# SSD head groups run in pairs with pinned TensorE order, one PSUM tile for the token transposes, and parameter loads moved to the SP queue

A Trainium2 kernel in Tile, reviewed for correctness before it was run.

## The reference

~~~python
import jax, jax.numpy as jnp
from jax import lax
import numpy as np
D_MODEL = 2048
BATCH = 1
SEQ = 256
DEPTH = 1
DEC_BATCH = 1
DEC_SEQ = 32
PAST_LEN = 512
CHUNK = 64
D_POOL = 1024
POOL_WINDOWS = (2, 4, 8, 16)
N_POOL_GROUPS = 4
POOL_GROUP = D_POOL // N_POOL_GROUPS
POOL_HIST = max(POOL_WINDOWS) - 1
D_SSD = 2048
SSD_HEAD_DIM = 64
SSD_HEADS = D_SSD // SSD_HEAD_DIM
SSD_GROUPS = 2
HEADS_PER_GROUP = SSD_HEADS // SSD_GROUPS
D_STATE = 128
SSD_CONV = 4
CONV_DIM = D_SSD + 2 * SSD_GROUPS * D_STATE
D_MIX = D_POOL + D_SSD
D_IN_PROJ = D_POOL + D_SSD + CONV_DIM + SSD_HEADS
D_FF = 5632
FFN_CONV = 3
EPS = 1e-6
kernel_name = "pool_ssd_hybrid_streaming_step"
def rmsnorm(x, g):
    xf = x.astype(jnp.float32)
    y = xf * lax.rsqrt(jnp.mean(xf * xf, axis=-1, keepdims=True) + EPS)
    return (y * g.astype(jnp.float32)).astype(x.dtype)
def causal_dwconv(x, hist, w, b):
    k = w.shape[0]
    s = x.shape[1]
    ext = jnp.concatenate([hist.astype(x.dtype), x], axis=1)
    out = ext[:, 0:s] * w[0]
    for i in range(1, k):
        out = out + ext[:, i:i + s] * w[i]
    return out + b, ext[:, -(k - 1):]
def pool_mixer(u, hist, pos, w_pool, pool_scale):
    s = u.shape[1]
    ext = jnp.concatenate([hist.astype(u.dtype), u], axis=1)
    cs = jnp.cumsum(ext.astype(jnp.float32), axis=1)
    cs = jnp.pad(cs, ((0, 0), (1, 0), (0, 0)))
    end = cs[:, POOL_HIST + 1:]
    means = []
    for gi, w in enumerate(POOL_WINDOWS):
        sl = slice(gi * POOL_GROUP, (gi + 1) * POOL_GROUP)
        start = cs[:, POOL_HIST + 1 - w:POOL_HIST + 1 - w + s, sl]
        cnt = jnp.minimum(pos + 1, w).astype(jnp.float32)[None, :, None]
        means.append((end[..., sl] - start) / cnt)
    mean = jnp.concatenate(means, axis=-1)
    d = (mean - u.astype(jnp.float32)).astype(u.dtype)
    d = d.reshape(u.shape[0], s, N_POOL_GROUPS, POOL_GROUP)
    y = jnp.einsum('bsgc,gcd->bsgd', d, w_pool).reshape(u.shape)
    return y * pool_scale, ext[:, -POOL_HIST:]
def ssd_scan(xh, dt, A, Bm, Cm, D, h0):
    b, s = xh.shape[0], xh.shape[1]
    q = min(CHUNK, s)
    c = s // q
    G, J, P, N = SSD_GROUPS, HEADS_PER_GROUP, SSD_HEAD_DIM, D_STATE
    xc = (xh * dt[..., None]).reshape(b, c, q, G, J, P)
    Bc = Bm.reshape(b, c, q, G, N)
    Cc = Cm.reshape(b, c, q, G, N)
    a = jnp.moveaxis((dt * A).reshape(b, c, q, G, J), 2, -1)
    acum = jnp.cumsum(a, axis=-1)
    diff = acum[..., :, None] - acum[..., None, :]
    causal = jnp.tril(jnp.ones((q, q), dtype=bool))
    lmat = jnp.exp(jnp.where(causal, diff, -jnp.inf))
    cb = jnp.einsum('bclgn,bcsgn->bcgls', Cc, Bc)
    y_diag = jnp.einsum('bcgls,bcgjls,bcsgjp->bclgjp', cb, lmat, xc)
    decay_states = jnp.exp(acum[..., -1:] - acum)
    states = jnp.einsum('bclgn,bcgjl,bclgjp->bcgjpn', Bc, decay_states, xc)
    chunk_decay = jnp.exp(acum[..., -1])
    def step(h, inp):
        dec, st = inp
        return dec[..., None, None] * h + st, h
    h_last, h_prev = lax.scan(step, h0, (jnp.moveaxis(chunk_decay, 1, 0), jnp.moveaxis(states, 1, 0)))
    h_prev = jnp.moveaxis(h_prev, 0, 1)
    y_off = jnp.einsum('bclgn,bcgjpn,bcgjl->bclgjp', Cc, h_prev, jnp.exp(acum))
    y = (y_diag + y_off).reshape(b, s, G, J, P) + D[..., None] * xh
    return y, h_last
def ssd_mixer(z, xbc, dt_raw, conv_hist, h0, conv_w, conv_b, dt_bias, a_log, d_skip, norm_g):
    b, s = z.shape[0], z.shape[1]
    G, J, P, N = SSD_GROUPS, HEADS_PER_GROUP, SSD_HEAD_DIM, D_STATE
    xbc, new_conv = causal_dwconv(xbc, conv_hist, conv_w, conv_b)
    xbc = jax.nn.silu(xbc).astype(jnp.float32)
    xs = xbc[..., :D_SSD].reshape(b, s, G, J, P)
    Bm = xbc[..., D_SSD:D_SSD + G * N].reshape(b, s, G, N)
    Cm = xbc[..., D_SSD + G * N:].reshape(b, s, G, N)
    dt = jax.nn.softplus(dt_raw.astype(jnp.float32) + dt_bias.astype(jnp.float32)).reshape(b, s, G, J)
    A = -jnp.exp(a_log.astype(jnp.float32)).reshape(G, J)
    h0f = h0.astype(jnp.float32).reshape(b, G, J, P, N)
    y, h_last = ssd_scan(xs, dt, A, Bm, Cm, d_skip.astype(jnp.float32).reshape(G, J), h0f)
    y = y * jax.nn.silu(z.astype(jnp.float32)).reshape(b, s, G, J, P)
    yg = y.reshape(b, s, G, J * P)
    yg = yg * lax.rsqrt(jnp.mean(yg * yg, axis=-1, keepdims=True) + EPS)
    yg = yg * norm_g.astype(jnp.float32).reshape(G, J * P)
    y_out = yg.reshape(b, s, D_SSD).astype(z.dtype)
    return y_out, new_conv, h_last.reshape(b, SSD_HEADS, P, N).astype(h0.dtype)
def run_layer(x, pos, hist_pool, hist_sconv, h0, hist_fconv, p):
    xn = rmsnorm(x, p['norm_mix_pre'])
    proj = xn @ p['w_in']
    o1 = D_POOL
    o2 = o1 + D_SSD
    o3 = o2 + CONV_DIM
    u, z, xbc, dt_raw = proj[..., :o1], proj[..., o1:o2], proj[..., o2:o3], proj[..., o3:]
    y_pool, new_pool = pool_mixer(u, hist_pool, pos, p['w_pool'], p['pool_scale'])
    y_ssd, new_sconv, new_h = ssd_mixer(z, xbc, dt_raw, hist_sconv, h0, p['ssd_conv_w'], p['ssd_conv_b'],
                                        p['ssd_dt_bias'], p['ssd_a_log'], p['ssd_d'], p['ssd_norm'])
    mix = jnp.concatenate([y_pool, y_ssd], axis=-1) @ p['w_out']
    x = x + rmsnorm(mix, p['norm_mix_post'])
    hn = rmsnorm(x, p['norm_ffn_pre'])
    up = hn @ p['w_up']
    up, new_fconv = causal_dwconv(up, hist_fconv, p['ffn_conv_w'], p['ffn_conv_b'])
    gate, val = up[..., :D_FF], up[..., D_FF:]
    f = (jax.nn.silu(gate) * val) @ p['w_down']
    x = x + rmsnorm(f, p['norm_ffn_post'])
    return x, new_pool, new_sconv, new_h, new_fconv
def setup_inputs(seed: int = 0) -> dict:
    key = jax.random.key(seed)
    ks = jax.random.split(key, 32)
    f32 = jnp.float32
    nrm = lambda k, shape, sc: jax.random.normal(k, shape, f32) * sc
    gain = lambda k, shape: 1.0 + 0.1 * jax.random.normal(k, shape, f32)
    dt0 = jnp.exp(jax.random.uniform(ks[10], (DEPTH, SSD_HEADS), f32, np.log(1e-3), np.log(1e-1)))
    return {
        "x_prompt": nrm(ks[0], (BATCH, SEQ, D_MODEL), 1.0),
        "x_sample": nrm(ks[1], (DEC_BATCH, DEC_SEQ, D_MODEL), 1.0),
        "cache_pool": nrm(ks[2], (DEPTH, DEC_BATCH, POOL_HIST, D_POOL), 1.0),
        "state_ssd_conv": nrm(ks[3], (DEPTH, DEC_BATCH, SSD_CONV - 1, CONV_DIM), 1.0),
        "state_ssd": nrm(ks[4], (DEPTH, DEC_BATCH, SSD_HEADS, SSD_HEAD_DIM, D_STATE), 0.1),
        "state_ffn_conv": nrm(ks[5], (DEPTH, DEC_BATCH, FFN_CONV - 1, 2 * D_FF), 1.0),
        "norm_mix_pre": gain(ks[6], (DEPTH, D_MODEL)),
        "w_in": nrm(ks[7], (DEPTH, D_MODEL, D_IN_PROJ), D_MODEL ** -0.5),
        "w_pool": nrm(ks[8], (DEPTH, N_POOL_GROUPS, POOL_GROUP, POOL_GROUP), POOL_GROUP ** -0.5),
        "pool_scale": gain(ks[9], (DEPTH, D_POOL)),
        "ssd_conv_w": nrm(ks[11], (DEPTH, SSD_CONV, CONV_DIM), SSD_CONV ** -0.5),
        "ssd_conv_b": nrm(ks[12], (DEPTH, CONV_DIM), 0.02),
        "ssd_dt_bias": dt0 + jnp.log(-jnp.expm1(-dt0)),
        "ssd_a_log": jnp.log(jax.random.uniform(ks[13], (DEPTH, SSD_HEADS), f32, 1.0, 16.0)),
        "ssd_d": gain(ks[14], (DEPTH, SSD_HEADS)),
        "ssd_norm": gain(ks[15], (DEPTH, D_SSD)),
        "w_out": nrm(ks[16], (DEPTH, D_MIX, D_MODEL), D_MIX ** -0.5),
        "norm_mix_post": gain(ks[17], (DEPTH, D_MODEL)),
        "norm_ffn_pre": gain(ks[18], (DEPTH, D_MODEL)),
        "w_up": nrm(ks[19], (DEPTH, D_MODEL, 2 * D_FF), D_MODEL ** -0.5),
        "ffn_conv_w": nrm(ks[20], (DEPTH, FFN_CONV, 2 * D_FF), FFN_CONV ** -0.5),
        "ffn_conv_b": nrm(ks[21], (DEPTH, 2 * D_FF), 0.02),
        "w_down": nrm(ks[22], (DEPTH, D_FF, D_MODEL), D_FF ** -0.5),
        "norm_ffn_post": gain(ks[23], (DEPTH, D_MODEL)),
    }
def reference(x_prompt, x_sample, cache_pool, state_ssd_conv, state_ssd, state_ffn_conv,
              norm_mix_pre, w_in, w_pool, pool_scale, ssd_conv_w, ssd_conv_b, ssd_dt_bias,
              ssd_a_log, ssd_d, ssd_norm, w_out, norm_mix_post, norm_ffn_pre, w_up,
              ffn_conv_w, ffn_conv_b, w_down, norm_ffn_post):
    bp, sp = x_prompt.shape[0], x_prompt.shape[1]
    sd = x_sample.shape[1]
    dtp = x_prompt.dtype
    pos_p = jnp.arange(sp, dtype=jnp.int32)
    pos_s = PAST_LEN + jnp.arange(sd, dtype=jnp.int32)
    zp_pool = jnp.zeros((bp, POOL_HIST, D_POOL), dtp)
    zp_sconv = jnp.zeros((bp, SSD_CONV - 1, CONV_DIM), dtp)
    zp_h = jnp.zeros((bp, SSD_HEADS, SSD_HEAD_DIM, D_STATE), state_ssd.dtype)
    zp_fconv = jnp.zeros((bp, FFN_CONV - 1, 2 * D_FF), dtp)
    xp, xs = x_prompt, x_sample
    pool_p, pool_s, sconv_p, sconv_s, h_p, h_s, fconv_p, fconv_s = [], [], [], [], [], [], [], []
    for l in range(DEPTH):
        p = dict(norm_mix_pre=norm_mix_pre[l], w_in=w_in[l], w_pool=w_pool[l], pool_scale=pool_scale[l],
                 ssd_conv_w=ssd_conv_w[l], ssd_conv_b=ssd_conv_b[l], ssd_dt_bias=ssd_dt_bias[l],
                 ssd_a_log=ssd_a_log[l], ssd_d=ssd_d[l], ssd_norm=ssd_norm[l], w_out=w_out[l],
                 norm_mix_post=norm_mix_post[l], norm_ffn_pre=norm_ffn_pre[l], w_up=w_up[l],
                 ffn_conv_w=ffn_conv_w[l], ffn_conv_b=ffn_conv_b[l], w_down=w_down[l],
                 norm_ffn_post=norm_ffn_post[l])
        xp, a1, a2, a3, a4 = run_layer(xp, pos_p, zp_pool, zp_sconv, zp_h, zp_fconv, p)
        xs, b1, b2, b3, b4 = run_layer(xs, pos_s, cache_pool[l], state_ssd_conv[l], state_ssd[l],
                                       state_ffn_conv[l], p)
        pool_p.append(a1); sconv_p.append(a2); h_p.append(a3); fconv_p.append(a4)
        pool_s.append(b1); sconv_s.append(b2); h_s.append(b3); fconv_s.append(b4)
    return (xp, xs,
            jnp.stack(pool_p), jnp.stack(pool_s),
            jnp.stack(sconv_p), jnp.stack(sconv_s),
            jnp.stack(h_p), jnp.stack(h_s),
            jnp.stack(fconv_p), jnp.stack(fconv_s))
_drawn_inputs = setup_inputs
def setup_inputs(seed=0):
    import zlib
    import numpy as np
    out = dict(_drawn_inputs(seed))
    spreads = {}
    factors = {'ffn_conv_b': 3.462}
    for name, (base, spread) in spreads.items():
        noise = np.random.default_rng([zlib.crc32(name.encode()), seed]).standard_normal(out[name].shape)
        drawn = base * np.exp(spread * noise) if base else spread * noise
        out[name] = __import__('jax').numpy.asarray(drawn.astype(out[name].dtype))
    for name, factor in factors.items():
        out[name] = (out[name] * factor).astype(out[name].dtype)
    return out
~~~

## The kernel before

This version passed the check below.

Parts that the change does not touch are left out, as marked.

~~~python
from contextlib import ExitStack
import concourse.bass as bass
import concourse.tile as tile
from concourse import mybir
from concourse._compat import with_exitstack
from concourse.masks import make_identity
F32 = mybir.dt.float32
F32R = mybir.dt.float32r
AF = mybir.ActivationFunctionType
ALU = mybir.AluOpType
AX = mybir.AxisListType
PSUM = bass.MemoryType.PSUM
DRAM = bass.MemoryType.DRAM
P = 128
TC = {"schedule_with_timeline_sim": True}
D_MODEL = 2048
NP_ = 256
NS = 32
NT = NP_ + NS
D_POOL = 1024
D_SSD = 2048
CONV = 2560
HEADS = 32
D_FF = 5632
EPS = 1e-6
KD = D_MODEL // P
NX = D_SSD // P
NF = D_FF // P
NXC = CONV // P
NU = D_POOL // P
BLK = ((0, P), (P, P), (NP_, NS))
WINDOWS = (2, 4, 8, 16)
HALF = NF // 2
MW = 416
EVAC = 100
XS_RATE = (0, 0, 0, 1, 0, 1, 0, 1)
Z_RATE = (1, 0, 1, 0, 1, 1, 1, 0)
@with_exitstack
def body(
    ctx: ExitStack,
    tc: tile.TileContext,
    x_in,
    g0_in,
    par1_in,
    par2_in,
    hp_in,
    state_ssd,
    w_first,
    w_dt,
    w_in,
    w_pool,
# ... lines 52 to 62 left out
):
    nc = tc.nc
    act, dve, pool, pe, sp = nc.scalar, nc.vector, nc.gpsimd, nc.tensor, nc.sync
    const = ctx.enter_context(tc.tile_pool(name="const", bufs=1))
    wpool = ctx.enter_context(tc.tile_pool(name="wpool", bufs=4))
    shift = ctx.enter_context(tc.tile_pool(name="shift", bufs=1))
    shift_t = shift.tile([P, 32], F32, name="shift_t")
    apool = ctx.enter_context(tc.tile_pool(name="apool", bufs=16))
    bpool = ctx.enter_context(tc.tile_pool(name="bpool", bufs=20))
    acc_ps = ctx.enter_context(tc.tile_pool(name="acc_ps", bufs=5, space=PSUM))
    aux_ps = ctx.enter_context(tc.tile_pool(name="aux_ps", bufs=3, space=PSUM))
    dram = ctx.enter_context(tc.tile_pool(name="dram", bufs=1, space=DRAM))
    def aux(shape, name):
        return aux_ps.tile(shape, F32, tag="aux", name=name)
    def atile(name):
        return apool.tile([P, 2, NT], F32R, tag="a", name=name)
    def btile(name):
        return bpool.tile([P, NT], F32, tag="b", name=name)
    def split_from(a, src, scale=None):
        if scale is None:
            act.activation(a[:, 0, :], src, AF.Copy)
            dve.tensor_tensor(a[:, 1, :], src, a[:, 0, :].bitcast(F32), op=ALU.subtract)
        else:
            return (
                act.activation(a[:, 0, :], src, AF.Copy, scale=scale),
                dve.scalar_tensor_tensor(
                    a[:, 1, :], src, scale, a[:, 0, :].bitcast(F32), op0=ALU.mult, op1=ALU.subtract
                ),
            )
    def wtile(part, n, nc_):
        t = wpool.tile([P, 1024 + 64], F32R, tag=part, name="w" + part)
        return t[:, 58 : 58 + n * nc_].rearrange("p (k c) -> p k c", k=n)
    ahead = [0]
    def fetch_w(view, kb, nk, c0, nc_):
        raw = wpool.tile([P, nk, nc_], F32, tag="raw", name="raw")
        with tc.high_priority(offset=ahead[0]):
            sp.dma_start(out=raw, in_=view[:, c0 // 256, kb : kb + nk, :nc_])
        return raw
    def split_w(raw, kb, nk, nc_, after=()):
        out = []
        step = min(nk, 1024 // nc_)
        for k in range(0, nk, step):
            n = min(step, nk - k)
            hi = wtile("hi", n, nc_)
            lo = wtile("lo", n, nc_)
            with ExitStack() as order:
                order.enter_context(tc.high_priority(offset=ahead[0]))
                for ins in after:
                    order.enter_context(tc.issue_after(ins.ins))
                act.activation(hi, raw[:, k : k + n, :], AF.Copy)
                dve.tensor_tensor(lo, raw[:, k : k + n, :], hi.bitcast(F32), op=ALU.subtract)
            out.append([(kb + k + i, hi[:, i, :], lo[:, i, :]) for i in range(n)])
        return out
    def mm3(out, wh, wl, a, start, stop):
        pe.matmul(out, wh, a[:, 0, :], start=start, stop=False)
        pe.matmul(out, wh, a[:, 1, :], start=False, stop=False)
        pe.matmul(out, wl, a[:, 0, :], start=False, stop=stop)
    def project(view, groups, acts, ksplit, before=None, done=None, spare=0, hold=()):
        n_all = sum(-(-w // P) for _, w in groups)
        accs = [
            acc_ps.tile([P, NT], F32, tag="acc", name="acc") if m < n_all - spare else aux([P, NT], "acc_x")
            for m in range(n_all)
        ]
        k_first, k_last = ksplit[0][0], ksplit[-1][0] + ksplit[-1][1] - 1
        after = before(*ksplit[0]) if before else None
        for i, (kb, n) in enumerate(ksplit):
            raws = [fetch_w(view, kb, n, c0, w) for c0, w in groups]
            nxt = None
            if before and i + 1 < len(ksplit):
                nxt = before(*ksplit[i + 1])
            m0 = 0
            for raw, (c0, w) in zip(raws, groups):
                parts = split_w(raw, kb, n, w, ((after or ()) if m0 else ()) + (hold if i else ()))
                for q, part in enumerate(parts):
                    for m in range(w // P):
                        c = slice(m * P, (m + 1) * P)
                        for k, hi, lo in part:
                            mm3(accs[m0 + m], hi[:, c], lo[:, c], acts[k], k == k_first, k == k_last)
                        if done and i + 1 == len(ksplit) and q + 1 == len(parts):
                            done(m0 + m, accs[m0 + m])
                m0 += w // P
            after = nxt
        return accs
    def blocks_out(d, t, src, pool_):
        s = pool_.tile([P, NT], F32, tag="blocks", bufs=1, name="blocks")
        dve.transpose(s, src)
        dv = d[:, t * P : (t + 1) * P].rearrange("(j r) (i f) -> i r j f", r=32, f=32)
        for i in range(4):
            sp.dma_start(out=dv[i], in_=s[32 * i : 32 * (i + 1), :].rearrange("r (j f) -> r j f", f=32))
    K16 = [(0, 8), (8, 8)]
    ident = const.tile([P, P], F32, name="ident")
    make_identity(nc, ident)
    mean = const.tile([P, P], F32, name="mean")
    pool.memset(mean, 1.0 / D_MODEL)
    tri = const.tile([P, P], F32, name="tri")
    pool.memset(tri, 1.0)
    pool.affine_select(
        out=tri, in_=tri, pattern=[[1, P]], compare_op=ALU.is_ge, fill=0.0, base=0, channel_multiplier=-1
    )
    eps_t = const.tile([P, 1], F32, name="eps_t")
    pool.memset(eps_t, EPS)
    pool.memset(shift_t, 0.0)
    warm = const.tile([P, 1], F32, name="warm")
    tc.keep_in_program_order(act.activation(warm, eps_t, AF.Copy))
    rec = const.tile([P, 16], F32, name="rec")
    for t in range(16):
        pool.memset(rec[:, t : t + 1], 1.0 / (t + 1))
    NE = 4
    ebuf = []
    for i in range(NE):
        e = const.tile([P, 326], F32, name=f"ebuf{i}")
        pool.memset(e, 0.0)
        ebuf.append(e)
    NB = 60 + 48
    N1 = NB + 100 + 24 + NX
    par1 = const.tile([P, N1], F32, name="par1")
    pc = const.tile([P, 120], F32, name="pc")
    pf = const.tile([P, 6, NF * 2], F32, name="pf")
    hp = const.tile([HEADS, 2], F32, name="hp")
    pah = const.tile([P, 100], F32, name="pah")
    g_ssd = const.tile([P, NX], F32, name="g_ssd")
    g_mix_pre = const.tile([P, KD], F32, name="g0")
    rstd = const.tile([P, NT], F32, tag="spread", bufs=3, name="rstd")
    g_mix_post, g_ffn_pre, g_ffn_post = (par1[:, 60 + KD * i : 60 + KD * (i + 1)] for i in range(3))
    p_scale = par1[:, NB + 100 : NB + 108]
    dcol = par1[:, NB + 124 :]
    start = ExitStack()
    xin = start.enter_context(tc.tile_pool(name="xin", bufs=1))
    xT = xin.tile([P, KD, NT], F32, name="xT")
    wdt = xin.tile([P, KD, HEADS], F32, name="wdt")
    xsum = xin.tile([P, NT], F32, name="xsum")
    xn = []
    def input_tiles(kb, n):
        sp.dma_start(out=xT[:, kb : kb + n, :], in_=x_in[:, kb : kb + n, :])
    def input_squares(k):
        if k == 0:
            act.activation(xsum, xT[:, k, :], AF.Square)
        else:
            q = xin.tile([P, NT], F32, tag="xsq", bufs=4, name="xsq")
            act.activation(q, xT[:, k, :], AF.Square)
            pool.tensor_tensor(xsum, xsum, q, op=ALU.add)
    def root(o, p_, scale=1.0):
        act.activation(o, p_, AF.Sqrt, bias=eps_t[: p_.shape[0]], scale=scale)
        return dve.reciprocal(o, o)
    def input_rstd():
        p_ = aux([P, NT], "prs")
        pe.matmul(p_, mean, xsum, start=True, stop=True)
        root(rstd, p_)
    act.dma_start(out=g_mix_pre, in_=g0_in)
    input_tiles(0, 1)
    cut = []
    idle = aux([P, P], "idle")
    for i in range(9):
        tc.keep_in_program_order(pe.matmul(idle, mean, mean, start=True, stop=True))
    first = [acc_ps.tile([P, NT], F32, tag="acc", name="acc") if m < 5 else aux([P, NT], "acc_x") for m in range(6)]
    chunks = ((0, 1), (1, 1)) + tuple((k, 2) for k in range(2, KD, 2))
    x_with = {0: (1, 1), 1: (2, 2), 2: (4, 2), 4: (6, 3), 6: (9, 3), 8: (12, 4)}
    for kb, n in chunks:
        raw = wpool.tile([P, n, 768], F32, tag="raw", name="raw")
        sp.dma_start(out=raw, in_=w_first[:, kb : kb + n, :])
        if kb in x_with:
            input_tiles(*x_with[kb])
        if kb == 1:
            pool.dma_start(out=wdt, in_=w_dt)
        if kb == 2:
            pool.dma_start(out=par1, in_=par1_in)
            pool.dma_start(out=hp, in_=hp_in)
        if kb == 6:
            pool.dma_start(out=pc, in_=par2_in[:, :120])
            pool.dma_start(out=pf, in_=par2_in[:, 120:].rearrange("p (r t) -> p r t", r=6))
        for k in range(kb, kb + n):
            a = atile("xn")
            with ExitStack() as order:
                for ins in cut[k - 2] if k > 2 else ():
                    order.enter_context(tc.issue_after(ins.ins))
                split_from(a, xT[:, k, :], g_mix_pre[:, k : k + 1])
            xn.append(a)
            hi, lo = wtile("hi", 1, 768)[:, 0, :], wtile("lo", 1, 768)[:, 0, :]
            step = 256 if k == 0 else 768
            for c in range(0, 768, step):
# ... lines 243 to 245 left out
                )
            cut.append((w_hi, w_lo))
            for t in range(k - 1, k) if 0 < k < 9 else range(2 * k - 10, 2 * k - 8) if 8 < k < 13 else ():
                with tc.issue_after(cut[k - 1][0].ins):
                    input_squares(t)
            if k == 14:
                input_rstd()
            for m in range(6):
                c = slice(m * P, (m + 1) * P)
                mm3(first[m], hi[:, c], lo[:, c], a, k == 0, k == KD - 1)
    sel4 = const.tile([P, HEADS], F32, name="sel4")
    dve.tensor_reduce(sel4, ident.rearrange("p (q h) -> p h q", h=HEADS), axis=AX.X, op=ALU.add)
    dve.tensor_tensor(wdt, wdt, g_mix_pre.unsqueeze(2).broadcast_to([P, KD, HEADS]), op=ALU.mult)
    p_ = aux([P, NT], "pdt")
    for r in range(4):
        for q in range(4):
            k = 4 * q + r
            pe.matmul(p_[HEADS * q : HEADS * (q + 1), :], wdt[:, k, :], xT[:, k, :], start=r == 0, stop=r == 3)
    v4 = const.tile([P, NT], F32, tag="spread", bufs=3, name="v4")
    dve.tensor_tensor(v4, p_, rstd, op=ALU.mult)
    first_dt = aux([HEADS, NT], "pv")
    pe.matmul(first_dt, sel4, v4, start=True, stop=True)
    act.activation(pah, par1[:, NB : NB + 100], AF.Copy, scale=0.5)
    act.activation(g_ssd, par1[:, NB + 108 : NB + 124], AF.Copy, scale=0.5)
    ahead[0] = 200
    start.close()
    win = w_in
    O_Z, O_X = D_POOL, D_POOL + D_SSD
    mixer = ExitStack()
    mp = mixer.enter_context(tc.tile_pool(name="mixer", bufs=1))
    scan_one = mp.tile([HEADS, NT], F32, name="scan_one")
    pool.memset(scan_one, 1.0)
    for c in range(0, NT, 64):
        pool.memset(scan_one[:, c : c + 1], 0.0)
    id32 = ident[:HEADS, :HEADS]
    sc_stage = const.tile([P, 2, 3, NXC], F32, name="sc_stage")
    np_stage = const.tile([P, 2, 15, NU], F32, name="np_stage")
    hist_c = par1[:, 0:60].rearrange("p (r t) -> p r t", t=NXC)
    hist_u = pc.rearrange("p (r t) -> p r t", t=NU)
    cw = pah[:, 0:80].rearrange("p (r t) -> p r t", t=NXC)
    cb_ = pah[:, 80:100]
    n_conv = [0]
    more = [mp.tile([P, 326], F32, name=f"ebuf{NE + i}") for i in range(2)]
    for e in more:
        pool.memset(e, 0.0)
    def conv_in(i, p_):
        e = (ebuf + more)[n_conv[0] % (NE + 2)]
        n_conv[0] += 1
        with tc.high_priority(offset=EVAC):
            dve.tensor_tensor(e[:, 3:259], p_[:, :NP_], rstd[:, :NP_], op=ALU.mult)
            dve.tensor_tensor(e[:, 262:294], p_[:, NP_:], rstd[:, NP_:], op=ALU.mult)
        pool.tensor_copy(e[:, 259:262], hist_c[:, :, i])
        return e
    def conv_out(i, e, out):
        pool.tensor_copy(
            sc_stage[:, :, :, i], e[:, 256:326].rearrange("p (s c) -> p s c", c=35)[:, :, 0:3]
        )
        c = mp.tile([P, 291], F32, tag="conv", bufs=2, name="conv")
# ... lines 304 to 308 left out
        th = mp.tile([P, 291], F32, tag="tanh", bufs=2, name="tanh")
# ... lines 310 to 312 left out
    v = mp.tile([HEADS, NT], F32, tag="z", bufs=4, name="v")
    dve.tensor_scalar(v, first_dt, hp[:, 0:1], None, op0=ALU.add)
    bc_in = [conv_in(NX + i, first[i]) for i in range(4)]
    xs_in = {}
    def htile(name, n=NT, tag=None):
        return mp.tile([HEADS, n], F32, tag=tag or name, name=name, bufs={"z": 4}.get(tag, 2) if tag else 1)
# ... lines 319 to 321 left out
    den = htile("den", tag="sq")
    dve.tensor_scalar(den, e_, 2.0, None, op0=ALU.add)
    dve.reciprocal(den, den)
    dve.tensor_tensor(e_, e_, den, op=ALU.mult)
    s2 = htile("s2", tag="sq")
    dve.tensor_tensor(s2, e_, e_, op=ALU.mult)
    ser = htile("ser", tag="z")
    dve.tensor_scalar(ser, s2, 1.0 / 17, None, op0=ALU.mult)
    for k in range(15, 1, -2):
        dve.scalar_tensor_tensor(ser, ser, 1.0 / k, s2, op0=ALU.add, op1=ALU.mult)
    dve.scalar_tensor_tensor(ser, ser, 1.0, e_, op0=ALU.add, op1=ALU.mult)
    dve.tensor_scalar(v, v, 0.0, None, op0=ALU.max)
    dt = htile("dt", tag="gsum")
    dve.scalar_tensor_tensor(dt, ser, 2.0, v, op0=ALU.mult, op1=ALU.add)
    aneg = htile("aneg", 1)
    act.activation(aneg, hp[:, 1:2], AF.Exp)
    adt = den
    dve.tensor_scalar(adt, dt, aneg, -1.0, op0=ALU.mult, op1=ALU.mult)
    r = htile("r", tag="z")
    dve.tensor_tensor_scan(r, scan_one, adt, 0.0, op0=ALU.mult, op1=ALU.add)
    g = mp.tile([HEADS, 2, MW], F32, tag="m", bufs=2, name="g")[:, 0, :]
    t0, t1, t2 = r[:, 63:64], r[:, 127:128], r[:, 191:192]
    t12 = htile("t12", 1)
    dve.tensor_tensor(t12, t1, t2, op=ALU.add)
    dve.tensor_scalar(g[:, 0:64], r[:, 0:64], t0, None, op0=ALU.subtract)
    dve.tensor_copy(g[:, 64:128], r[:, 64:128])
    dve.tensor_scalar(g[:, 128:192], r[:, 128:192], t1, None, op0=ALU.add)
    dve.tensor_scalar(g[:, 192:256], r[:, 192:256], t12, None, op0=ALU.add)
    dve.tensor_scalar(g[:, 256:320], r[:, 128:192], t2, None, op0=ALU.subtract)
    dve.tensor_copy(g[:, 320:416], r[:, 192:288])
    g_d = dram.tile([HEADS, MW], F32, name="g_d")
    sp.dma_start(out=g_d, in_=g)
    dec = htile("dec", tag="gsum")
    for (o, n), go, last in zip(BLK, (0, 256, 384), (255, 383, 415)):
        act.activation(dec[:, o : o + n], g[:, go : go + n], AF.Exp, bias=g[:, last : last + 1], scale=-1.0)
    dve.tensor_tensor(dec, dec, dt, op=ALU.mult)
    tok = mp.tile([P, 3, 2, HEADS], F32, name="tok")
    tokd = const.tile([P, 3, HEADS], F32, name="tokd")
    dec_s = mp.tile([HEADS, 4, NS], F32, name="dec_s")
    dve.tensor_copy(dec_s, dec[:, NP_:].unsqueeze(1).broadcast_to([HEADS, 4, NS]))
    dec_s = dec_s.rearrange("h r s -> h (r s)")
    for b, (go, o) in enumerate(((0, 0), (256, P), (288, NT - P))):
        p_ = aux([P, 3, HEADS], "ptok")
        pe.transpose(p_[:, 0, :], g[:, go : go + P], id32)
        pe.transpose(p_[:, 1, :], dt[:, o : o + P], id32)
        pe.transpose(p_[:, 2, :], dec_s if b == 2 else dec[:, o : o + P], id32)
        dve.tensor_copy(tok[:, b, :, :], p_[:, 0:2, :])
        dve.tensor_copy(tokd[:, b, :], p_[:, 2, :])
    bc = []
    for i in range(4):
        o = btile("bc")
        conv_out(NX + i, bc_in[i], o)
        bc.append(o)
    b_d = dram.tile([NT, 2 * P], F32, name="b_d")
    cbt = mp.tile([P, 2, MW], F32, name="cbt")
    pool.memset(cbt, 0.0)
    for gi in range(2):
        blocks_out(b_d, gi, bc[gi], mp)
        p_ = aux([P, MW], "pcb")
        pe.matmul(p_[:, 0:256], bc[gi][:, 0:P], bc[2 + gi][:, 0:NP_], start=True, stop=True)
        pe.matmul(p_[:, 256:384], bc[gi][:, P:NP_], bc[2 + gi][:, P:NP_], start=True, stop=True)
        pe.matmul(p_[:, 384:], bc[gi][:, NT - P :], bc[2 + gi][:, NP_:], start=True, stop=True)
        dve.tensor_tensor(cbt[:, gi, 0:128], p_[:, 0:128], tri, op=ALU.mult)
        dve.tensor_copy(cbt[:, gi, 128:256], p_[:, 128:256])
        dve.tensor_tensor(cbt[:, gi, 256:384], p_[:, 256:384], tri, op=ALU.mult)
        dve.tensor_tensor(cbt[P - NS :, gi, 384:], p_[P - NS :, 384:], tri[P - NS :, P - NS :], op=ALU.mult)
    xs = []
    elast = const.tile([P, HEADS + 32], F32, name="elast")
    def ssd_four(q):
        c = slice(2 * P * q, 2 * P * q + 2 * P)
        gb = mp.tile([P, 4, MW], F32, tag="gb", bufs=2, name="gb")
        sp.dma_start(out=gb, in_=g_d[4 * q : 4 * q + 4, :].unsqueeze(0).broadcast_to([P, 4, MW]))
        h0t = mp.tile([P, 2 * P], F32, tag="h0t", bufs=2, name="h0t")
        sp.dma_start(out=h0t, in_=state_ssd[:, c])
        xw = mp.tile([P, 3, 2 * P], F32, tag="xw", bufs=2, name="xw")
        sp.dma_start(out=xw[:, 0:2, :], in_=xs_d[:NP_, c].rearrange("(b p) c -> p b c", p=P))
        sp.dma_start(out=xw[:, 2, :], in_=xs_d[NT - P :, c])
        ce = mp.tile([P, 4, NS], F32, tag="ce", bufs=2, name="ce")
        act.activation(ce, gb[:, :, 384:], AF.Exp)
        act.activation(elast[:, 4 * q : 4 * q + 4], gb[:, :, MW - 1], AF.Exp)
        cs = bc[2 + q // 4][:, NP_:]
        dve.tensor_tensor(ce, ce, cs.unsqueeze(1).broadcast_to([P, 4, NS]), op=ALU.mult)
        w = tok[:, :, 1, 4 * q : 4 * q + 4].unsqueeze(3).broadcast_to([P, 3, 4, 64])
        x4 = xw.rearrange("p b (r q) -> p b r q", r=4)
        dve.tensor_tensor(x4, x4, w, op=ALU.mult)
        m = mp.tile([P, 4, MW], F32, tag="m", bufs=2, name="m")
        for j in range(4):
            h = 4 * q + j
            for b, (lo_, hi_) in enumerate(((0, 256), (256, 384), (384, MW))):
                act.activation(
                    m[:, j, lo_:hi_], gb[:, j, lo_:hi_], AF.Relu, bias=tok[:, b, 0, h : h + 1], scale=-1.0
                )
        act.activation(m, m, AF.Exp, scale=-1.0)
        gi = q // 4
        dve.tensor_tensor(m, m, cbt[:, gi : gi + 1, :].broadcast_to([P, 4, MW]), op=ALU.mult)
        ys = [aux([P, NT], "py") for _ in range(2)]
        for k in range(4):
            for j in range(4):
                c = slice(64 * j, 64 * j + 64)
                y = ys[j // 2][64 * (j % 2) : 64 * (j % 2) + 64, :]
                if k == 0:
                    pe.matmul(y[:, 0:256], xw[:, 0, c], m[:, j, 0:256], start=True, stop=False)
                elif k == 1:
                    pe.matmul(y[:, 128:256], xw[:, 1, c], m[:, j, 256:384], start=False, stop=True)
                elif k == 2:
                    pe.matmul(y[:, 256:], xw[:, 2, c], m[:, j, 384:], start=True, stop=False)
                else:
                    pe.matmul(y[:, 256:], h0t[:, c], ce[:, j, :], start=False, stop=True)
        for i in range(2):
            t = 2 * q + i
            dve.scalar_tensor_tensor(xs[t], xs[t], dcol[:, t : t + 1], ys[i], op0=ALU.mult, op1=ALU.add)
    def gate_rstd(t):
        p_ = aux([P, NT], "psum_g")
        pe.matmul(p_, mean, gsum[t], start=True, stop=True)
        o = const.tile([P, NT], F32, tag="spread", bufs=3, name="rg")
        root(o, p_, 0.5)
        return o
    def sq_add(accum, src, pool_, first_):
        if first_:
            act.activation(accum, src, AF.Square)
        else:
            q = pool_.tile([P, NT], F32, tag="sq", bufs=2, name="sq")
            act.activation(q, src, AF.Square)
            pool.tensor_tensor(accum, accum, q, op=ALU.add)
    gsum = [mp.tile([P, NT], F32, tag="gsum", bufs=2, name="gsum") for _ in range(2)]
    zs = {}
    def gate_in(t, p_):
        z = mp.tile([P, NT], F32, tag="z", bufs=4, name="z")
        with tc.high_priority(offset=EVAC):
            dve.tensor_tensor(z, p_, rstd, op=ALU.mult)
        zs[t] = z
    def gate_silu(t):
        th = mp.tile([P, NT], F32, tag="tanh", bufs=2, name="tanh_z")
        act.activation(th, zs[t], AF.Tanh, scale=0.5)
        dve.scalar_tensor_tensor(zs[t], th, 1.0, zs[t], op0=ALU.add, op1=ALU.mult)
    def gate_mul(t):
        dve.tensor_tensor(xs[t], xs[t], zs[t], op=ALU.mult)
        sq_add(gsum[t // 8], xs[t], mp, t % 8 == 0)
    def xs_evac(i, ps):
        for j in range(2):
            xs_in[2 * i + j] = conv_in(2 * i + j, ps[j])
    def xs_conv(i):
        for j in range(2):
            o = btile("xs")
            conv_out(2 * i + j, xs_in[2 * i + j], o)
            blocks_out(xs_d, 2 * i + j, o, mp)
            xs.append(o)
    xs_d = dram.tile([NT, D_SSD], F32, name="xs_d")
    xs_evac(0, first[4:6])
    fours = list(range(NX // 2))
    gates = list(range(NX))
    done = [-1]
    rg = []
    def run_fours(n):
        for _ in range(n):
            if fours and 2 * fours[0] + 1 < len(xs):
                q = fours.pop(0)
                ssd_four(q)
                done[0] = 2 * q + 1
    def run_gates():
        while gates and gates[0] in zs and gates[0] <= done[0]:
            gate_mul(gates.pop(0))
    for i in range(1, NX // 2):
        ps = project(win, [(O_X + 256 * i, 256)], xn, K16)
        xs_evac(i, ps)
        xs_conv(i - 1)
        run_fours(XS_RATE[i])
    for i in range(NX // 2):
        ps = project(win, [(O_Z + 256 * i, 256)], xn, K16)
        for j in range(2):
            gate_in(2 * i + j, ps[j])
        if i == 0:
            xs_conv(NX // 2 - 1)
        run_fours(Z_RATE[i])
        for j in range(2):
            gate_silu(2 * i + j)
        run_gates()
        if i == 4:
            assert gates[0] >= 8
            rg.append(gate_rstd(0))
        if i > 4:
            for t in range(3 * i - 15, min(8, 3 * i - 12)):
                dve.tensor_tensor(xs[t], xs[t], rg[0], op=ALU.mult)
    run_fours(NX)
    run_gates()
    assert not gates and not fours
    ups = [project(win, [(768, 256)], xn, K16)]
    rg.append(gate_rstd(1))
    mixer.close()
    outp = ExitStack()
    op_ = outp.enter_context(tc.tile_pool(name="outp", bufs=1))
    mixp = {}
    for i in (6, 7, 4, 5, 2, 3, 0, 1):
        mixp[i] = op_.tile([P, 2, NT], F32R, name=f"mixp{i}")
    xT = op_.tile([P, KD, NT], F32, name="xT2")
    msum = op_.tile([P, NT], F32, name="msum")
    bhi = op_.tile([P, 2, 3, P], F32R, name="bhi")
    msq = [op_.tile([P, NT], F32, name=f"msq{m}") for m in range(2)]
    xsum = op_.tile([P, NT], F32, name="xsum")
    poolp = ExitStack()
    up_ = poolp.enter_context(tc.tile_pool(name="poolp", bufs=1))
    ubuf = []
    for i in range(4):
        e = up_.tile([P, 350], F32, name=f"ubuf{i}")
        pool.memset(e, 0.0)
        ubuf.append(e)
    uin = {}
    mix = [None] * (NU + NX)
    n_u = [0]
    u_of = {}
    def pool_in(i, p_):
        u = u_of[i] = ubuf[n_u[0] % 4]
        n_u[0] += 1
        with tc.high_priority(offset=EVAC):
            dve.tensor_tensor(u[:, 15:271], p_[:, :NP_], rstd[:, :NP_], op=ALU.mult)
            dve.tensor_tensor(u[:, 286:318], p_[:, NP_:], rstd[:, NP_:], op=ALU.mult)
        pool.tensor_copy(u[:, 271:286], hist_u[:, :, i])
    def pool_tile(i):
        u = u_of[i]
        w = WINDOWS[i // 2]
        pool.tensor_copy(
            np_stage[:, :, :, i], u[:, 256:350].rearrange("p (s c) -> p s c", c=47)[:, :, 0:15]
        )
        cur, k = u, 1
        while k < w:
            s = up_.tile([P, 318], F32, tag="win", bufs=3, name="win")
# ... lines 548 to 552 left out
        d = up_.tile([P, NT], F32, tag="dpool", bufs=2, name="dpool")
        dve.scalar_tensor_tensor(d[:, :NP_], cur[:, 15:271], 1.0 / w, u[:, 15:271], op0=ALU.mult, op1=ALU.subtract)
        dve.scalar_tensor_tensor(d[:, NP_:], cur[:, 286:318], 1.0 / w, u[:, 286:318], op0=ALU.mult, op1=ALU.subtract)
        a = up_.tile([P, 2, NT], F32R, tag="du", bufs=4, name="du")
        split_from(a, d)
        uin[i] = a
    def pool_group(i):
        raw = fetch_w(w_pool, 0, 2, 256 * i, 256)
        wq = split_w(raw, 0, 2, 256)[0]
        for j in range(2):
            o = acc_ps.tile([P, NT], F32, tag="acc", name="acc")
# ... lines 564 to 568 left out
            mix[2 * i + j] = a
    for n, i in enumerate((3, 2, 1, 0)):
        ps = ups.pop() if n == 0 else project(win, [(256 * i, 256)], xn, K16)
        for j in range(2):
            pool_in(2 * i + j, ps[j])
        if n:
            pool_tile(2 * i + 2)
            pool_tile(2 * i + 3)
            pool_group(i + 1)
    for t in range(NX):
        a = atile("mixs")
        if t >= 8:
            with tc.issue_after(low.ins):
                dve.tensor_tensor(xs[t], xs[t], rg[1], op=ALU.mult)
        _, low = split_from(a, xs[t], g_ssd[:, t : t + 1])
        mix[NU + t] = a
        if t == 3:
# ... lines 586 to 588 left out
    x1 = []
    p_m = aux([P, NT], "psum_m")
    last_sq = []
    def mix_out(p_):
        m = len(x1)
        o = btile("mg")
        if m < KD - 2:
            sq_add(msum, p_, op_, m == 0)
        else:
            q = msq[m - KD + 2]
            with tc.high_priority(offset=400):
                act.activation(q, p_, AF.Square)
            last_sq.append(q)
        act.activation(o, p_, AF.Copy, scale=g_mix_post[:, m : m + 1])
        x1.append(o)
    stp = []
    top, odd = slice(0, 2 * NS), (slice(0, NS), slice(2 * NS, 3 * NS))
    def token_rows(eng, tile, src, c):
        if isinstance(tile, list):
            for b in range(2):
                eng.dma_start(out=tile[b], in_=src[P * b : P * (b + 1), c])
            last_ = tile[2]
        else:
            eng.dma_start(out=tile[:, 0:2, :], in_=src[:NP_, c].rearrange("(b p) c -> p b c", p=P))
            last_ = tile[:, 2, :]
        for r in range(4):
            eng.dma_start(out=last_[NS * r : NS * (r + 1), :], in_=src[NP_:, c])
    def sx_tile():
        return stp[0].tile([P, 3, 512], F32, tag="sx", name="sx")
    def state_pool():
        poolp.close()
        sp_ = outp.enter_context(tc.tile_pool(name="stp", bufs=1))
        blo = sp_.tile([P, 2, 2, P], F32R, name="blo")
        stp.extend((sp_, blo))
        b = sx_tile()[:, :, : 2 * P]
        token_rows(pool, b, b_d, slice(0, 2 * P))
        b = b.rearrange("p t (g n) -> p t g n", g=2)
        for gi in range(2):
            act.activation(bhi[:, gi], b[:, :, gi, :], AF.Copy)
            dve.tensor_tensor(blo[:, gi], b[:, 0:2, gi, :], bhi[:, gi, 0:2, :].bitcast(F32), op=ALU.subtract)
            for q in odd:
                dve.tensor_tensor(
                    bhi[q, gi, 2, :], b[q, 2, gi, :], bhi[q, gi, 2, :].bitcast(F32), op=ALU.subtract
                )
    def state_slot():
        return atile("st").rearrange("p a t -> p (a t)")[:, :512]
    def state_load(j, apart=False):
        if not stp:
            state_pool()
        w = tokd[:, :, 8 * j : 8 * j + 8].unsqueeze(3).broadcast_to([P, 3, 8, 64])
        x = [state_slot().bitcast(F32) for _ in range(3)] if apart else sx_tile()
        token_rows(pool, x, xs_d, slice(512 * j, 512 * j + 512))
        if apart:
            for b in (2, 0, 1):
                x4 = x[b].rearrange("p (r q) -> p r q", r=8)
                dve.tensor_tensor(x4, x4, w[:, b], op=ALU.mult)
            return x
        x4 = x.rearrange("p b (r q) -> p b r q", r=8)
        dve.tensor_tensor(x4, x4, w, op=ALU.mult)
        return x if j != 2 else [x[:, b, :] for b in range(3)]
    def state_old(j, apart=False):
        if apart:
            h = [btile("sh")[:, :256] for _ in range(2)]
        else:
            h = [stp[0].tile([P, 512], F32, tag="sh", name="sh")]
# ... lines 654 to 660 left out
    def state_in(x, apart=False):
# ... lines 662 to 664 left out
        else:
            hi = stp[0].tile([P, 3, 512], F32R, tag="shi", name="shi")
            lo = stp[0].tile([P, 2, 512], F32R, tag="slo", name="slo")
# ... lines 668 to 679 left out
    def state_p(j, hi, lo, ho, pin=False):
        st = acc_ps.tile([P, 512], F32, tag="acc", name="pst")
# ... lines 682 to 688 left out
    def state_s(j, hi, h, pin=False):
        st = acc_ps.tile([P, 512], F32, tag="acc", name="psts")
# ... lines 691 to 746 left out
    rm = const.tile([P, NT], F32, tag="spread", bufs=3, name="rm")
    root(rm, p_m)
    out_temp = lambda: op_.tile([P, NT], F32, tag="sq", bufs=2, name="sq")
    hn = []
    p_t = aux([P, NT], "psum_t")
    up1 = [(aux([P, NT], "acc_x") if m in (3, 4) else acc_ps.tile([P, NT], F32, tag="acc", name="acc")) for m in range(7)]
# ... lines 753 to 765 left out
    for k in range(KD):
        if k % 2 == 0:
            raw = wpool.tile([P, 2, 896], F32, tag="raw", name="raw")
# ... lines 769 to 794 left out
        for m in range(7):
# ... lines 796 to 800 left out
            if k == KD - 1 and m == 1:
                r2 = const.tile([P, NT], F32, tag="spread", bufs=3, name="r2")
# ... lines 803 to 806 left out
    x1d = dram.tile([NT, D_MODEL], F32, name="x1d")
    outp.close()
    ffn = ExitStack()
    fp = ffn.enter_context(tc.tile_pool(name="ffn", bufs=1))
    wuv, wdv = w_up, w_down
    fc_stage = fp.tile([P, 8 * NF + 48], F32, name="fc_stage")[:, : 8 * NF].rearrange("p (s r t) -> p s r t", s=2, r=2)
    nconv = [0]
    def fconv(i, p_):
# ... lines 815 to 823 left out
        c = fp.tile([P, 290], F32, tag="fc", bufs=6, name="fc")
# ... lines 825 to 829 left out
    def finish_pair(cg, cv):
        act.activation(cg, cg, AF.Silu)
        fr = fp.tile([P, NT], F32, tag="fr", bufs=2, name="fr")
        dve.tensor_tensor(fr[:, :NP_], cg[:, :NP_], cv[:, :NP_], op=ALU.mult)
        dve.tensor_tensor(fr[:, NP_:], cg[:, 258:], cv[:, 258:], op=ALU.mult)
        a = fp.tile([P, 2, NT], F32R, tag="fa", bufs=23, name="fa")
        split_from(a, fr)
        f.append(a)
    conv_ = {}
    def up(kind, j, view=None):
        def out(m, p_):
            conv_[kind, j + m] = fconv(kind * NF + j + m, p_)
# ... lines 842 to 871 left out
    fsum = fp.tile([P, NT], F32, tag="fc", bufs=6, name="fsum")
    tc.keep_in_program_order(act.activation(warm, eps_t, AF.Sqrt))
    xr = []
    for q in range(4):
        for b in range(2):
            t = apool.tile([P, 512], F32, tag="a", name="xr")
            sp.dma_start(out=t, in_=x1d[b * P : (b + 1) * P, 512 * q : 512 * (q + 1)])
            xr.append(t)
    xr_s = apool.tile([P, 512], F32, tag="a", name="xr_s")
    for q in range(4):
        sp.dma_start(out=xr_s[NS * q : NS * (q + 1), :], in_=x1d[NP_:NT, 512 * q : 512 * (q + 1)])
    ft = [apool.tile([P, 512], F32, tag="a", name="ft") for _ in range(6)]
    ft += [bpool.tile([P, NT], F32, tag="b", name="ft3") for _ in range(2)]
    ft_s = apool.tile([P, 512], F32, tag="a", name="ft_s")
    fd = dram.tile([NT, D_MODEL], F32, name="fd")
    K_RUN = 6
    A, B = slice(P, NT), slice(0, P)
    AB = (((1, P, P), (2, NP_, NS)), ((0, 0, P),))
    rf = const.tile([P, 3], F32, name="rf")
# ... lines 891 to 964 left out
    p1 = [acc_ps.tile([P, NT], F32, tag="acc", name="low") for _ in range(2)]
    pa = [acc_ps.tile([P, 2, NT - P], F32, tag="acc", name="run_a") for _ in range(2)]
    pb = [acc_ps.tile([P, 2, P], F32, tag="acc", name="run_b"), aux([P, 2, P], "run_b")]
    fsq = [fp.tile([P, NT], F32, tag="fr", bufs=2, name="fsq") for _ in range(2)]
# ... lines 969 to 993 left out
    last.update({1: acc_ps.tile([P, 2 * P], F32, tag="acc", name="pft"), 2: aux([P, 2 * P], "pft")})
# ... lines 995 to 1016 left out
    p_f.append(acc_ps.tile([P, 4], F32, tag="acc", name="psum_f"))
    last[0] = acc_ps.tile([P, 2 * P], F32, tag="acc", name="pft")
    feature_sums(fsum, 1, True, False)
    y_ps = acc_ps.tile([P, 512], F32, tag="acc", name="y_ps")
# ... lines 1021 to 1026 left out
    diag = fp.tile([P, NT], F32, tag="fr", bufs=2, name="diag")[:, :P]
# ... lines 1028 to 1034 left out
_OUTS = [
# ... lines 1036 to 1074 left out
def kernel(**inputs):
# ... lines 1076 to 1080 left out
    for name, a in _layout(_np, inputs).items():
        a = _np.ascontiguousarray(a)
        arrays[f"in_{name}"] = a
        args.append(nc.dram_tensor(f"in_{name}", a.shape, mybir.dt.from_np(a.dtype), kind="ExternalInput").ap())
    for i, shape in enumerate(_OUTS):
        args.append(nc.dram_tensor(f"out_{i}", shape, F32, kind="ExternalOutput").ap())
# ... lines 1087 to 1102 left out
~~~

## The change

The scan over SSD head groups is split into a preparation half (`four_in`) and a matmul half (`four_out`). Groups then run two at a time, so that TensorE gets one dense burst of 32 matmuls instead of scattered short ones. The nine small token transposes share a single PSUM tile and are evacuated by two copies, with the source that is ready last transposed first. Parameter loads leave the GpSimd queue and are issued later on SP, and the first weight chunks become smaller so that the opening projection starts sooner.

~~~diff
--- before.py
+++ after.py
@@ -32,10 +32,10 @@
 WINDOWS = (2, 4, 8, 16)
 HALF = NF // 2
 MW = 416
 EVAC = 100
-XS_RATE = (0, 0, 0, 1, 0, 1, 0, 1)
-Z_RATE = (1, 0, 1, 0, 1, 1, 1, 0)
+XS_RATE = (0, 0, 0, 0, 0, 0, 0, 2)
+Z_RATE = (0, 0, 2, 0, 2, 0, 2, 0)
 @with_exitstack
 def body(
     ctx: ExitStack,
     tc: tile.TileContext,
@@ -214,23 +214,22 @@
     idle = aux([P, P], "idle")
     for i in range(9):
         tc.keep_in_program_order(pe.matmul(idle, mean, mean, start=True, stop=True))
     first = [acc_ps.tile([P, NT], F32, tag="acc", name="acc") if m < 5 else aux([P, NT], "acc_x") for m in range(6)]
-    chunks = ((0, 1), (1, 1)) + tuple((k, 2) for k in range(2, KD, 2))
+    chunks = ((0, 1), (1, 1), (2, 1), (3, 1)) + tuple((k, 2) for k in range(4, KD, 2))
     x_with = {0: (1, 1), 1: (2, 2), 2: (4, 2), 4: (6, 3), 6: (9, 3), 8: (12, 4)}
     for kb, n in chunks:
         raw = wpool.tile([P, n, 768], F32, tag="raw", name="raw")
         sp.dma_start(out=raw, in_=w_first[:, kb : kb + n, :])
         if kb in x_with:
             input_tiles(*x_with[kb])
-        if kb == 1:
-            pool.dma_start(out=wdt, in_=w_dt)
-        if kb == 2:
-            pool.dma_start(out=par1, in_=par1_in)
-            pool.dma_start(out=hp, in_=hp_in)
-        if kb == 6:
-            pool.dma_start(out=pc, in_=par2_in[:, :120])
-            pool.dma_start(out=pf, in_=par2_in[:, 120:].rearrange("p (r t) -> p r t", r=6))
+        if kb == 8:
+            sp.dma_start(out=wdt, in_=w_dt)
+            sp.dma_start(out=par1, in_=par1_in)
+            sp.dma_start(out=hp, in_=hp_in)
+        if kb == 10:
+            sp.dma_start(out=pc, in_=par2_in[:, :120])
+            sp.dma_start(out=pf, in_=par2_in[:, 120:].rearrange("p (r t) -> p r t", r=6))
         for k in range(kb, kb + n):
             a = atile("xn")
             with ExitStack() as order:
                 for ins in cut[k - 2] if k > 2 else ():
@@ -359,15 +358,20 @@
     tokd = const.tile([P, 3, HEADS], F32, name="tokd")
     dec_s = mp.tile([HEADS, 4, NS], F32, name="dec_s")
     dve.tensor_copy(dec_s, dec[:, NP_:].unsqueeze(1).broadcast_to([HEADS, 4, NS]))
     dec_s = dec_s.rearrange("h r s -> h (r s)")
-    for b, (go, o) in enumerate(((0, 0), (256, P), (288, NT - P))):
-        p_ = aux([P, 3, HEADS], "ptok")
-        pe.transpose(p_[:, 0, :], g[:, go : go + P], id32)
-        pe.transpose(p_[:, 1, :], dt[:, o : o + P], id32)
-        pe.transpose(p_[:, 2, :], dec_s if b == 2 else dec[:, o : o + P], id32)
-        dve.tensor_copy(tok[:, b, :, :], p_[:, 0:2, :])
-        dve.tensor_copy(tokd[:, b, :], p_[:, 2, :])
+    def tok_out():
+        p_ = aux([P, 3, 3, HEADS], "ptok")
+        jobs = [(2, 2, dec_s)] + [(b, 2, dec[:, P * b : P * b + P]) for b in range(2)]
+        for b, (go, o) in enumerate(((0, 0), (256, P), (288, NT - P))):
+            jobs += [(b, 0, g[:, go : go + P]), (b, 1, dt[:, o : o + P])]
+        for n, (b, i, src) in enumerate(jobs):
+            ins = pe.transpose(p_[:, b, i, :], src, id32)
+            if n:
+                tc.keep_in_program_order(ins)
+        dve.tensor_copy(tok, p_[:, :, 0:2, :])
+        dve.tensor_copy(tokd, p_[:, :, 2, :])
+    tok_out()
     bc = []
     for i in range(4):
         o = btile("bc")
         conv_out(NX + i, bc_in[i], o)
@@ -386,9 +390,9 @@
         dve.tensor_tensor(cbt[:, gi, 256:384], p_[:, 256:384], tri, op=ALU.mult)
         dve.tensor_tensor(cbt[P - NS :, gi, 384:], p_[P - NS :, 384:], tri[P - NS :, P - NS :], op=ALU.mult)
     xs = []
     elast = const.tile([P, HEADS + 32], F32, name="elast")
-    def ssd_four(q):
+    def four_in(q):
         c = slice(2 * P * q, 2 * P * q + 2 * P)
         gb = mp.tile([P, 4, MW], F32, tag="gb", bufs=2, name="gb")
         sp.dma_start(out=gb, in_=g_d[4 * q : 4 * q + 4, :].unsqueeze(0).broadcast_to([P, 4, MW]))
         h0t = mp.tile([P, 2 * P], F32, tag="h0t", bufs=2, name="h0t")
@@ -412,28 +416,39 @@
                     m[:, j, lo_:hi_], gb[:, j, lo_:hi_], AF.Relu, bias=tok[:, b, 0, h : h + 1], scale=-1.0
                 )
         act.activation(m, m, AF.Exp, scale=-1.0)
         gi = q // 4
-        dve.tensor_tensor(m, m, cbt[:, gi : gi + 1, :].broadcast_to([P, 4, MW]), op=ALU.mult)
-        ys = [aux([P, NT], "py") for _ in range(2)]
+        got = dve.tensor_tensor(m, m, cbt[:, gi : gi + 1, :].broadcast_to([P, 4, MW]), op=ALU.mult)
+        return xw, h0t, ce, m, got
+    def four_out(q, ys, xw, h0t, ce, m, _, after=None):
+        ops = []
         for k in range(4):
             for j in range(4):
                 c = slice(64 * j, 64 * j + 64)
                 y = ys[j // 2][64 * (j % 2) : 64 * (j % 2) + 64, :]
                 if k == 0:
-                    pe.matmul(y[:, 0:256], xw[:, 0, c], m[:, j, 0:256], start=True, stop=False)
+                    ops.append((y[:, 0:256], xw[:, 0, c], m[:, j, 0:256], True, False))
                 elif k == 1:
-                    pe.matmul(y[:, 128:256], xw[:, 1, c], m[:, j, 256:384], start=False, stop=True)
+                    ops.append((y[:, 128:256], xw[:, 1, c], m[:, j, 256:384], False, True))
                 elif k == 2:
-                    pe.matmul(y[:, 256:], xw[:, 2, c], m[:, j, 384:], start=True, stop=False)
+                    ops.append((y[:, 256:], xw[:, 2, c], m[:, j, 384:], True, False))
                 else:
-                    pe.matmul(y[:, 256:], h0t[:, c], ce[:, j, :], start=False, stop=True)
+                    ops.append((y[:, 256:], h0t[:, c], ce[:, j, :], False, True))
+        for y, w_, v_, go, end in ops:
+            with ExitStack() as order:
+                if after is not None:
+                    order.enter_context(tc.issue_after(after.ins))
+                ins = pe.matmul(y, w_, v_, start=go, stop=end)
+            tc.keep_in_program_order(ins)
+            after = None
         for i in range(2):
             t = 2 * q + i
             dve.scalar_tensor_tensor(xs[t], xs[t], dcol[:, t : t + 1], ys[i], op0=ALU.mult, op1=ALU.add)
-    def gate_rstd(t):
+    def gate_rstd(t, pin=False):
         p_ = aux([P, NT], "psum_g")
-        pe.matmul(p_, mean, gsum[t], start=True, stop=True)
+        ins = pe.matmul(p_, mean, gsum[t], start=True, stop=True)
+        if pin:
+            tc.keep_in_program_order(ins)
         o = const.tile([P, NT], F32, tag="spread", bufs=3, name="rg")
         root(o, p_, 0.5)
         return o
     def sq_add(accum, src, pool_, first_):
@@ -472,13 +487,17 @@
     gates = list(range(NX))
     done = [-1]
     rg = []
     def run_fours(n):
-        for _ in range(n):
-            if fours and 2 * fours[0] + 1 < len(xs):
-                q = fours.pop(0)
-                ssd_four(q)
-                done[0] = 2 * q + 1
+        qs = [fours.pop(0) for _ in range(n) if fours]
+        if not qs:
+            return
+        assert 2 * qs[-1] + 1 < len(xs)
+        got = [four_in(q) for q in qs]
+        ys = [aux([P, NT], "py") for _ in range(3)] + [acc_ps.tile([P, NT], F32, tag="acc", name="py_a")]
+        for i, q in enumerate(qs):
+            four_out(q, ys[2 * i : 2 * i + 2], *got[i], after=None if i else got[-1][-1])
+        done[0] = 2 * qs[-1] + 1
     def run_gates():
         while gates and gates[0] in zs and gates[0] <= done[0]:
             gate_mul(gates.pop(0))
     for i in range(1, NX // 2):
@@ -491,19 +510,18 @@
         for j in range(2):
             gate_in(2 * i + j, ps[j])
         if i == 0:
             xs_conv(NX // 2 - 1)
+        if i == 4:
+            assert gates[0] >= 8
+            rg.append(gate_rstd(0, True))
         run_fours(Z_RATE[i])
         for j in range(2):
             gate_silu(2 * i + j)
         run_gates()
-        if i == 4:
-            assert gates[0] >= 8
-            rg.append(gate_rstd(0))
         if i > 4:
             for t in range(3 * i - 15, min(8, 3 * i - 12)):
                 dve.tensor_tensor(xs[t], xs[t], rg[0], op=ALU.mult)
-    run_fours(NX)
     run_gates()
     assert not gates and not fours
     ups = [project(win, [(768, 256)], xn, K16)]
     rg.append(gate_rstd(1))
~~~

## The check

The check is the build for the chip, then a run in the instruction-level simulator with its race detector on. The run must end, and the outputs must be finite and agree with the reference within bounds. The ways it can end:

A. it passes
B. a data race: two accesses to the same memory (SBUF, PSUM or DRAM) that nothing orders, a PSUM bank conflict among them
C. a semaphore race: a wait that different increments can meet, or an increment or clear that is not ordered with a wait and can change what the wait sees
D. deadlock or hang: instructions wait on each other for ever, whether the build finds the cycle, the simulator stops, or the run times out
E. NaN or inf turns up in an output or on the way
F. wrong values: finite, but they differ from the reference by more than the check allows
G. a read of memory that was never written or still holds another tile's data, or an access out of bounds
H. the build refuses the kernel: no space, an operand or instruction that the hardware rules do not allow, or a check of the builder such as low-precision accumulation
I. the chip stops the program with an error

## The review, before the run

**Schedule of the groups.** `XS_RATE` gives 2 at i=7. `Z_RATE` gives 2 at i=2, 4 and 6. The total is 8 = NX // 2, so dropping `run_fours(NX)` leaves nothing behind. At the first call `xs_conv(0..6)` has run, so `len(xs)` is 14 against a needed 4. From Z trip 0 on it is 16, so the assert holds. `done` goes 3, 7, 11, 15.

**Gates.** Trips 0 and 1 consume gates 0–3 under `done` = 3. Trip 2 reaches 7 before gates 4 and 5, and trip 3 takes 6 and 7. So `assert gates[0] >= 8` at trip 4 sees 8, and `gsum[0]` is complete although `gate_rstd(0, True)` now precedes `run_fours`. Trips 4–7 take gates 8–15, and both lists end empty. At most two `z` tiles are pending at a time, against `bufs=4`.

**PSUM slots.** The pools hold 5 + 3 banks. A pair takes three `aux` tiles and one `acc` tile (`py_a`).
- The earlier `aux` tiles `ptok`, `pcb`, `acc_x` and `psum_g` have their last reader earlier in the code.
- In `acc`, the worst overlap is two for the current projection, one `py_a` and two for the next, which makes five.
- `py_a` must be first written before the next projection's tiles. That only delays the projection, because no group needs a later projection.

**Pinned order.** Every `keep_in_program_order` instruction sits after its producers in the text. `gate_rstd(0, True)` needs gates 0–7, which come from groups 0–3, already traced. The pinned matmuls need `xw`, `m`, `ce` and `h0t`, none of which waits for a later TensorE instruction. Weight splits running ahead hold only `hi`/`lo` slots, which the groups never use. No cycle appears whether the pin binds against all TensorE work or only against other pins.

**`issue_after(after.ins)`.** The anchor is a VectorE multiply and the block traces only a matmul. The edge applies only to instructions on the anchor's engine, so this hold probably does nothing. That costs time at most. The data dependencies on `m` are tracked separately.

**SBUF reuse.** `gb`, `h0t`, `xw`, `ce` and `m` have `bufs=2`, exactly one pair. The next pair waits on readers in `four_in` or matmuls in `four_out`, all earlier. `g` shares tag `m`, and its last readers are the transposes in `tok_out`, before any group.

**Accumulation flags.** Per half bank the order is still columns 0:256 with start, 128:256 accumulating, 256: with start, 256: accumulating. The Trainium skill's PSUM page says a start clears written-bits over the whole bank in the touched quadrants. The second start comes after the 128:256 accumulation has finished, so nothing is lost. The two halves occupy different quadrants. This is the sequence that passed before.

**`tok_out`.** [P, 3, 3, 32] is 288 fp32, or 1152 bytes, inside one 2 KiB bank. The nine jobs cover every (b, i), so nothing is read unwritten. The offsets match the old loop: `g` at 0, 256, 288; `dt` at 0, 128, 160; `dec` at 0 and 128, with `dec_s` for b=2. Both copies have matching shapes. These transposes do not accumulate, so sharing a bank is harmless here.

**Loads.** The chunks still cover k = 0..15, and every key of `x_with` (0, 1, 2, 4, 6, 8) is still a chunk start. kb = 8 and 10 both occur, so all five parameter loads are issued. `wdt`, `par1` and `hp` are first used after the loop; `pc` and `pf` later still. They are plain copies into F32 tiles; the layout code is not shown, but nothing suggests a cast that would need GpSimd.

**Python plumbing.** `four_in` returns five values matching `xw, h0t, ce, m, _`. Slices in `ops` are built eagerly. `pe.transpose` must return its instruction, as `pe.matmul` visibly does.

**Numerics.** The same operations run on the same operands.

**Least trust:** the pinned pair in `run_fours`, which claims all three `aux` banks and one `acc` bank while the scheduler holds TensorE to program order.

A 0.79, B 0.02, C 0.01, D 0.09, E 0.01, F 0.03, G 0.01, H 0.03, I 0.01

Forecast: A.

## The result

The version passed the check. It also gave the right result on a Trainium2 chip.

## Which parts matter

Each of these was run through the same check:

- the change without its part at lines 36 to 218 (from `XS_RATE = (0, 0, 0, 1, 0, 1, 0, 1)`) of the kernel before: passed the check
- the change without its part at lines 225 to 369 (from `if kb == 1:`) of the kernel before: passed the check

## Why

The version passes, and it also passes with either of two parts taken back. None of these runs contains a broken form, so every slip named below is reasoning from the code and was not run.

**Group counts.** `XS_RATE` gives two groups at i=7, and `Z_RATE` gives two at each of i=2, 4 and 6. The total is eight, which equals NX // 2, so the removed `run_fours(NX)` had nothing left to do. The old rates sum to 3 + 5, also eight, which fits the pass with the first part left out. In that variant each call uses only `ys[0:2]`; the other two tiles are never written and so take no slot. A rate total below eight would have stopped at `assert not gates and not fours` at the latest.

**Pair buffers.** `gb`, `h0t`, `xw`, `ce` and `m` have `bufs=2`. `got = [four_in(q) for q in qs]` fills both slots before any `four_out` reads them. The previous users were read by the previous pair's instructions, which come earlier in the code. `g` shares tag `m`, and its last readers are in `tok_out`, also earlier. With `bufs=1`, the second `four_in` would wait for readers in the first `four_out`, which comes later in code order. If the `after` hold did add an edge, that wait would close a cycle, because the first matmul of the first `four_out` is held behind the second group's multiply.

**PSUM slots.** Tiles take a slot at first write. A pair uses three `aux` tiles and one `acc` tile. In `acc`, two current projection tiles, one `py_a` and two tiles of the next projection make five, which is the pool size. `psum_g` at trip 4 is read by `root` before the group matmuls in the code, so the third `py` tile can wait for it safely.

**Accumulation.** The list `ops` keeps the order of k: start on columns 0:256, accumulate on 128:256, start on 256:, accumulate on 256:. The Trainium skill's PSUM page says a start clears the written-bits of the whole bank in the quadrants it touches. If k=2 moved ahead of k=1, the 128:256 matmul would overwrite and lose the first block's share. `tc.keep_in_program_order(ins)` on each matmul guards this order, in addition to the serialisation of accesses to one bank. The two heads of a tile lie on partitions 0–63 and 64–127, so they are in different quadrants.

**Gate statistics.** Gates 0–3 go in Z trips 0 and 1, gates 4 and 5 in trip 2, and gates 6 and 7 in trip 3. At trip 4 `gates[0]` is 8, so `gsum[0]` is complete before `gate_rstd(0, True)`. The same call one trip earlier would have met the assert, with `gates[0]` at 6.

**Token transposes.** The tile `[P, 3, 3, HEADS]` takes 1152 bytes of a 2 KiB bank. The nine jobs write all nine (b, i) blocks before either copy reads them. A missing job would have left unwritten columns under the copies. The old loop already placed three transposes in one bank. The kernel also passes with the old loop and the old parameter loads restored.

**Loads.** The chunks still cover k = 0..15, and 8 and 10 are chunk starts. A key that is not a chunk start would skip its load, and the loop itself would give no message. All visible reads of `wdt`, `par1`, `hp`, `pc` and `pf` come after the loop. The Trainium skill's DMA page allows a cast only from GpSimd. The layout code is left out, so the accepted build is what shows that these SP copies need none.

**Not settled.** The exact reach of `keep_in_program_order` is not shown. `issue_after` acts on instructions of the anchor's own engine. The anchor here is a VectorE multiply and the block traces a TensorE matmul, so the hold probably adds no edge; no run removes it alone. The first partial version takes back the pairing, since its rates run one group per call, but it takes back the smaller first chunks with it. Neither partial version removes the split of `ssd_four` or the pinned matmul order.

## On a chip

The result states that the kernel was also right on a Trainium2 chip, so correctness is not left open for that run. By the Trainium skill's PSUM page, the chip raises no error when one start clears another group's written-bits, so on the chip only the comparison of values covers that order. Whether the new schedule is faster rests on nothing shown.

## The review in hindsight

The forecast was right. The deciding step was counting slots in code order: "In `acc`, the worst overlap is two for the current projection, one `py_a` and two for the next, which makes five", together with the trip-by-trip trace of `done` and `gates`. The written-bit argument also held, because `ops` keeps the old order of k.

One step was thinner than its conclusion. "Weight splits running ahead hold only `hi`/`lo` slots, which the groups never use" closes the slot question but not the queue question. Weight fetches and the group loads of `gb`, `h0t` and `xw` share the SP queue, and `fetch_w` runs at raised priority. The passing build and run closed the queue question, not a line quoted in the review.

The reading of `issue_after` as a hold without effect agrees with its description, and the review rightly treated it as a matter of time only.

## What to carry to other kernels

When work is regrouped into pairs, check that each tag filled by the preparation half has a slot for every member of the group, and count PSUM banks at first write, including the neighbours that share the tag. When TensorE order is pinned, place every producer of the pinned instructions earlier in the code and follow the shared DMA queue as well. For two accumulations in one bank and quadrant, confirm that no start falls between another group's start and its last accumulation, since the Trainium skill's PSUM page says such a loss raises no error. When a loop's chunk list and its load keys are edited separately, check that each key is still a chunk start.
